# PSUM bank assignment in the expert loop (partial-sum rotation and hidden-layer transposes) and the layer-norm inverse square root

A Trainium2 kernel in raw Bass, reviewed for correctness before it was run.

## The reference

~~~python
import math
import jax, jax.numpy as jnp
from jax import lax
import numpy as np
D_MODEL = 1024
BATCH = 1
SEQ = 256
DEPTH = 1
DEC_BATCH = 8
DEC_SEQ = 1
PAST_LEN = 2048
PAGE_SIZE = 128
D_CONV = D_MODEL
CONV_W = 3
D_SSM = D_MODEL
SSM_H = 16
SSM_GROUPS = D_SSM // SSM_H
STATE_N = 64
DT_MIN = 0.001
DT_MAX = 0.1
N_EXPERTS = 64
TOP_K = 8
N_ROUTE_GROUPS = 8
TOPK_GROUPS = 4
D_EXPERT = 256
D_SHARED = 256
ROUTED_SCALE = 2.5
LN_EPS = 1e-5
ALPHA = (2.0 * DEPTH) ** 0.25
BETA = (8.0 * DEPTH) ** -0.25
D_IN = 3 * D_CONV + D_SSM + 2 * D_MODEL
kernel_name = "hybrid_shortconv_s5_moe_decode_step"
F32 = jnp.float32
def layer_norm(x, g, b):
    xf = x.astype(F32)
    mu = jnp.mean(xf, axis=-1, keepdims=True)
    var = jnp.mean(jnp.square(xf - mu), axis=-1, keepdims=True)
    y = (xf - mu) * lax.rsqrt(var + LN_EPS) * g.astype(F32) + b.astype(F32)
    return y.astype(x.dtype)
def short_conv(u, prev, w):
    L = u.shape[1]
    full = jnp.concatenate([prev.astype(u.dtype), u], axis=1)
    y = full[:, 0:L] * w[0]
    for k in range(1, CONV_W):
        y = y + full[:, k:k + L] * w[k]
    return y, full[:, L:]
def ssm_discretize(a_re, a_im, log_dt):
    dt = jnp.exp(log_dt.astype(F32))[:, None]
    ar = a_re.astype(F32)
    ai = a_im.astype(F32)
    mag = jnp.exp(ar * dt)
    lr = mag * jnp.cos(ai * dt)
    li = mag * jnp.sin(ai * dt)
    den = ar * ar + ai * ai
    fr = ((lr - 1.0) * ar + li * ai) / den
    fi = (li * ar - (lr - 1.0) * ai) / den
    return lr, li, fr, fi
def ssm_combine(e1, e2):
    a1r, a1i, b1r, b1i = e1
    a2r, a2i, b2r, b2i = e2
    return (a2r * a1r - a2i * a1i,
            a2r * a1i + a2i * a1r,
            a2r * b1r - a2i * b1i + b2r,
            a2r * b1i + a2i * b1r + b2i)
def ssm_branch(u, h0r, h0i, a_re, a_im, log_dt, b_re, b_im, c_re, c_im, d_skip):
    bsz, L, _ = u.shape
    uf = u.astype(F32)
    ug = uf.reshape(bsz, L, SSM_GROUPS, SSM_H)
    lr, li, fr, fi = ssm_discretize(a_re, a_im, log_dt)
    br = b_re.astype(F32)
    bi = b_im.astype(F32)
    bbr = fr[..., None] * br - fi[..., None] * bi
    bbi = fr[..., None] * bi + fi[..., None] * br
    xr = jnp.einsum('blgh,gnh->blgn', ug, bbr)
    xi = jnp.einsum('blgh,gnh->blgn', ug, bbi)
    h0r = h0r.astype(F32)
    h0i = h0i.astype(F32)
    xr = xr.at[:, 0].add(lr * h0r - li * h0i)
    xi = xi.at[:, 0].add(lr * h0i + li * h0r)
    ar = jnp.broadcast_to(lr, (1, L) + lr.shape)
    ai = jnp.broadcast_to(li, (1, L) + li.shape)
    _, _, hr, hi = lax.associative_scan(ssm_combine, (ar, ai, xr, xi), axis=1)
    y = (jnp.einsum('blgn,ghn->blgh', hr, c_re.astype(F32))
         - jnp.einsum('blgn,ghn->blgh', hi, c_im.astype(F32)))
    y = y.reshape(bsz, L, D_SSM) + d_skip.astype(F32) * uf
    return y, hr[:, -1], hi[:, -1]
def moe_ffn(x, w_router, router_bias, w_gate, w_up, w_down, ws_gate, ws_up, ws_down):
    bsz, L, D = x.shape
    t = x.reshape(-1, D)
    scores = jax.nn.sigmoid(t.astype(F32) @ w_router.astype(F32))
    biased = scores + router_bias.astype(F32)
    grp = biased.reshape(-1, N_ROUTE_GROUPS, N_EXPERTS // N_ROUTE_GROUPS)
    grp_score = jnp.sum(lax.top_k(grp, 2)[0], axis=-1)
    _, gidx = lax.top_k(grp_score, TOPK_GROUPS)
    gmask = jnp.sum(jax.nn.one_hot(gidx, N_ROUTE_GROUPS, dtype=F32), axis=-2)
    emask = jnp.repeat(gmask, N_EXPERTS // N_ROUTE_GROUPS, axis=-1)
    _, eidx = lax.top_k(jnp.where(emask > 0, biased, -jnp.inf), TOP_K)
    w = jnp.take_along_axis(scores, eidx, axis=-1)
    w = w / jnp.sum(w, axis=-1, keepdims=True) * ROUTED_SCALE
    comb = jnp.sum(jax.nn.one_hot(eidx, N_EXPERTS, dtype=F32) * w[..., None], axis=-2)
    h = jax.nn.silu(jnp.einsum('td,edf->tef', t, w_gate)) * jnp.einsum('td,edf->tef', t, w_up)
    routed = jnp.einsum('tef,efd->td', h * comb[..., None].astype(h.dtype), w_down)
    shared = (jax.nn.silu(t @ ws_gate) * (t @ ws_up)) @ ws_down
    return (routed + shared).reshape(bsz, L, D)
def hybrid_layer(x, conv_prev, h0r, h0i, p):
    split_at = [D_CONV, 2 * D_CONV, 3 * D_CONV, 3 * D_CONV + D_SSM, 3 * D_CONV + D_SSM + D_MODEL]
    proj = x @ p['w_in'] + p['b_in']
    bg, cg, xc, us, ga, gb = jnp.split(proj, split_at, axis=-1)
    conv_out, conv_new = short_conv(cg * xc, conv_prev, p['conv_w'])
    ya = (bg * conv_out) @ p['w_conv_out']
    ys, hr, hi = ssm_branch(us, h0r, h0i, p['a_re'], p['a_im'], p['log_dt'],
                            p['ssm_b_re'], p['ssm_b_im'], p['ssm_c_re'], p['ssm_c_im'], p['ssm_d'])
    z = jax.nn.gelu(ys).astype(x.dtype)
    glu = z * jax.nn.sigmoid(z @ p['w_glu'] + p['b_glu'])
    yb = glu @ p['w_ssm_out']
    m = jax.nn.sigmoid(ga) * ya + jax.nn.sigmoid(gb) * yb
    x = layer_norm(ALPHA * x + m @ p['w_o'], p['ln1_g'], p['ln1_b'])
    f = moe_ffn(x, p['w_router'], p['router_bias'], p['w_gate'], p['w_up'], p['w_down'],
                p['ws_gate'], p['ws_up'], p['ws_down'])
    x = layer_norm(ALPHA * x + f, p['ln2_g'], p['ln2_b'])
    return x, conv_new, hr, hi
def run_trunk(x, conv_st, re_st, im_st, params):
    convs, res, ims = [], [], []
    for l in range(DEPTH):
        p = {k: v[l] for k, v in params.items()}
        x, c, r, i = hybrid_layer(x, conv_st[l], re_st[l], im_st[l], p)
        convs.append(c)
        res.append(r)
        ims.append(i)
    return x, jnp.stack(convs), jnp.stack(res), jnp.stack(ims)
def setup_inputs(seed: int = 0) -> dict:
    key = jax.random.key(seed)
    ks = jax.random.split(key, 33)
    nrm = lambda k, s, sc: jax.random.normal(k, s, F32) * sc
    L_ = DEPTH
    n_idx = jnp.arange(STATE_N, dtype=F32)
    return {
        'x_prompt': nrm(ks[0], (BATCH, SEQ, D_MODEL), 1.0),
        'x_sample': nrm(ks[1], (DEC_BATCH, DEC_SEQ, D_MODEL), 1.0),
        'state_conv': nrm(ks[2], (L_, DEC_BATCH, CONV_W - 1, D_CONV), 0.5),
        'state_ssm_re': nrm(ks[3], (L_, DEC_BATCH, SSM_GROUPS, STATE_N), 0.5),
        'state_ssm_im': nrm(ks[4], (L_, DEC_BATCH, SSM_GROUPS, STATE_N), 0.5),
        'w_in': nrm(ks[5], (L_, D_MODEL, D_IN), D_MODEL ** -0.5),
        'b_in': nrm(ks[6], (L_, D_IN), 0.02),
        'conv_w': nrm(ks[7], (L_, CONV_W, D_CONV), CONV_W ** -0.5),
        'w_conv_out': nrm(ks[8], (L_, D_CONV, D_MODEL), D_CONV ** -0.5),
        'a_re': -0.5 * jnp.exp(nrm(ks[9], (L_, SSM_GROUPS, STATE_N), 0.01)),
        'a_im': math.pi * n_idx + nrm(ks[10], (L_, SSM_GROUPS, STATE_N), 0.01),
        'log_dt': jax.random.uniform(ks[11], (L_, SSM_GROUPS), F32, math.log(DT_MIN), math.log(DT_MAX)),
        'ssm_b_re': nrm(ks[12], (L_, SSM_GROUPS, STATE_N, SSM_H), (2.0 * SSM_H) ** -0.5),
        'ssm_b_im': nrm(ks[13], (L_, SSM_GROUPS, STATE_N, SSM_H), (2.0 * SSM_H) ** -0.5),
        'ssm_c_re': nrm(ks[14], (L_, SSM_GROUPS, SSM_H, STATE_N), STATE_N ** -0.5),
        'ssm_c_im': nrm(ks[15], (L_, SSM_GROUPS, SSM_H, STATE_N), STATE_N ** -0.5),
        'ssm_d': nrm(ks[16], (L_, D_SSM), 1.0),
        'w_glu': nrm(ks[17], (L_, D_SSM, D_SSM), D_SSM ** -0.5),
        'b_glu': nrm(ks[18], (L_, D_SSM), 0.02),
        'w_ssm_out': nrm(ks[19], (L_, D_SSM, D_MODEL), D_SSM ** -0.5),
        'w_o': nrm(ks[20], (L_, D_MODEL, D_MODEL), BETA * D_MODEL ** -0.5),
        'ln1_g': 1.0 + nrm(ks[21], (L_, D_MODEL), 0.02),
        'ln1_b': nrm(ks[22], (L_, D_MODEL), 0.02),
        'w_router': nrm(ks[23], (L_, D_MODEL, N_EXPERTS), D_MODEL ** -0.5),
        'router_bias': nrm(ks[24], (L_, N_EXPERTS), 0.01),
        'w_gate': nrm(ks[25], (L_, N_EXPERTS, D_MODEL, D_EXPERT), D_MODEL ** -0.5),
        'w_up': nrm(ks[26], (L_, N_EXPERTS, D_MODEL, D_EXPERT), D_MODEL ** -0.5),
        'w_down': nrm(ks[27], (L_, N_EXPERTS, D_EXPERT, D_MODEL), BETA * D_EXPERT ** -0.5),
        'ws_gate': nrm(ks[28], (L_, D_MODEL, D_SHARED), D_MODEL ** -0.5),
        'ws_up': nrm(ks[29], (L_, D_MODEL, D_SHARED), D_MODEL ** -0.5),
        'ws_down': nrm(ks[30], (L_, D_SHARED, D_MODEL), BETA * D_SHARED ** -0.5),
        'ln2_g': 1.0 + nrm(ks[31], (L_, D_MODEL), 0.02),
        'ln2_b': nrm(ks[32], (L_, D_MODEL), 0.02),
    }
def reference(x_prompt, x_sample, state_conv, state_ssm_re, state_ssm_im,
              w_in, b_in, conv_w, w_conv_out, a_re, a_im, log_dt,
              ssm_b_re, ssm_b_im, ssm_c_re, ssm_c_im, ssm_d, w_glu, b_glu, w_ssm_out, w_o,
              ln1_g, ln1_b, w_router, router_bias, w_gate, w_up, w_down,
              ws_gate, ws_up, ws_down, ln2_g, ln2_b):
    params = {
        'w_in': w_in, 'b_in': b_in, 'conv_w': conv_w, 'w_conv_out': w_conv_out,
        'a_re': a_re, 'a_im': a_im, 'log_dt': log_dt,
        'ssm_b_re': ssm_b_re, 'ssm_b_im': ssm_b_im, 'ssm_c_re': ssm_c_re, 'ssm_c_im': ssm_c_im,
        'ssm_d': ssm_d, 'w_glu': w_glu, 'b_glu': b_glu, 'w_ssm_out': w_ssm_out, 'w_o': w_o,
        'ln1_g': ln1_g, 'ln1_b': ln1_b, 'w_router': w_router, 'router_bias': router_bias,
        'w_gate': w_gate, 'w_up': w_up, 'w_down': w_down,
        'ws_gate': ws_gate, 'ws_up': ws_up, 'ws_down': ws_down,
        'ln2_g': ln2_g, 'ln2_b': ln2_b,
    }
    bsz = x_prompt.shape[0]
    zero_conv = jnp.zeros((DEPTH, bsz, CONV_W - 1, D_CONV), x_prompt.dtype)
    zero_ssm = jnp.zeros((DEPTH, bsz, SSM_GROUPS, STATE_N), F32)
    y_prompt, conv_p, re_p, im_p = run_trunk(x_prompt, zero_conv, zero_ssm, zero_ssm, params)
    y_sample, conv_s, re_s, im_s = run_trunk(x_sample, state_conv, state_ssm_re, state_ssm_im, params)
    return (y_prompt, y_sample, conv_p, re_p, im_p, conv_s, re_s, im_s)
_drawn_inputs = setup_inputs
def setup_inputs(seed=0):
    import zlib
    import numpy as np
    out = dict(_drawn_inputs(seed))
    spreads = {}
    factors = {'a_re': 8.0, 'b_glu': 7.341, 'ln2_g': 2.892, 'ln2_b': 2.741}
    for name, (base, spread) in spreads.items():
        noise = np.random.default_rng([zlib.crc32(name.encode()), seed]).standard_normal(out[name].shape)
        drawn = base * np.exp(spread * noise) if base else spread * noise
        out[name] = __import__('jax').numpy.asarray(drawn.astype(out[name].dtype))
    for name, factor in factors.items():
        out[name] = (out[name] * factor).astype(out[name].dtype)
    return out
~~~

## The kernel before

This version passed the check below.

Parts that the change does not touch are left out, as marked.

~~~python
from contextlib import ExitStack
import numpy as np
import concourse.bass as bass
from concourse import mybir
ALU = mybir.AluOpType
ACT = mybir.ActivationFunctionType
AX = mybir.AxisListType
F32 = mybir.dt.float32
I32 = mybir.dt.int32
BF16 = mybir.dt.bfloat16
P = 128
D = 1024
KC = D // P
LP = 256
NS = 8
T = LP + NS
G, H, N = 64, 16, 64
NT = G * N // P
PB = P // 32
SEG = 64
NSEG = LP // SEG
SS = NS // NSEG
ROW = SEG + SS
HC = KC // 2
E = 64
F = 256
FC = F // P
TOPK, RG, TOPG = 8, 8, 4
EG = E // RG
ROUTED_SCALE = 2.5
EPS = 1e-5
ALPHA = 2.0 ** 0.25
TC = 3
US, CG, XC, BG, GA, GB, CONV, GLU, SSM, OUT = (i * KC for i in range(10))
STRIPS = 10 * KC
RING = 4
UNIT = 2
UNITS = NT // UNIT
TURN_AT = 5
X_FROM = CG + 3
Y_AFTER = [34, 35, 37, 38, 40, 41, 43, 44]
V_BIN = 0
V_BGLU = V_BIN + 6 * KC
V_CW = V_BGLU + KC
V_D = V_CW + 3 * KC
V_LN = V_D + KC
V_ARE = V_LN + 4 * KC
V_AIM = V_ARE + NT
V_LDT = V_AIM + NT
V_RB = V_LDT + NT
NV = V_RB + E
EXP_C = [1.0 / 5040, 1.0 / 720, 1.0 / 120, 1.0 / 24, 1.0 / 6, 0.5, 1.0, 1.0]
LN2_HI, LN2_LO = 0.693359375, -2.12194440e-4
PI2_A, PI2_B, PI2_C = 6.28125, 1.9350051879882812e-03, 3.0199159819567e-07
MAGIC = 12582912.0
GONE = -1e30
class Steps:
    def __init__(self, eng, sem):
        self.eng, self.sem, self.n = eng, sem, 0
    def did(self, ins):
        ins.then_inc(self.sem, 1)
        self.n += 1
        return self.n
    def settle(self):
        self.eng.wait_ge(self.sem, self.n)
def build(nc, x_t, w_front, vecs, b_sm, c_sm, h0, conv_state, w_router, w_gu, w_dn,
          o_y, o_conv_p, o_conv_s, o_ssm_p, o_ssm_s):
    with ExitStack() as ctx:
        def sb(name, shape, dt=F32):
            return ctx.enter_context(nc.sbuf_tensor(name, shape, dt))
        def sem(name):
            return ctx.enter_context(nc.semaphore(name))
        def carve(flat, *shapes):
            at, out = 0, []
            for shape in shapes:
                n = int(np.prod(shape))
                names = "abcd"[:len(shape)]
                v = flat[:, at:at + n].rearrange(f"p ({' '.join(names)}) -> p {' '.join(names)}", **{m: k for m, k in zip(names, shape)})
                out.append(v)
                at += n
            assert at <= flat.shape[1], (at, flat.shape)
            return out
        SL = 64
        SLOTS = 4
        PAIRS = E // 2
        BIG = float(1 << 20)
        GU_BANK = 0
        SUM_BANKS = (1, 4, 5)
        MEAN_BANK, SQUARE_BANK = (4, 7), (7, 2)
        SHARED_BANKS = (7, 6, 2, 3)
        LAST_BANKS = (1, 2, 3, 6, 0, 4, 5, 1)
        vec = sb("vec", [P, NV])
        ident = sb("ident", [P, P])
        ones = sb("ones", [P, P])
        tri = sb("tri", [P, P])
        tri16 = sb("tri16", [P, P], BF16)
        ones16 = sb("ones16", [P, P], BF16)
        mu = sb("mu", [P, 3, T])
        sml = sb("sml", [P, 24, NT])
        cst = sb("cst", [P, KC, 2, NS])
        rounds = sb("rounds", [P, 2], I32)
        idx = sb("idx", [P, 2], mybir.dt.uint32)
        xT = sb("xT", [P, KC, T])
        us = sb("us", [P, KC, T])
        cgb = sb("cgb", [P, KC, T])
        xcb = sb("xcb", [P, KC, T])
        bgb = sb("bgb", [P, KC, T])
        ring = sb("ring", [P, RING, KC, P])
        low = sb("low", [P, 6 * D])
        high = sb("high", [P, 2 * NT * T + 4096 + 2 * NT * SEG + NT * ROW + 2 * NT * 32 + 2 * NT * NS])
        b_in_sm, bb, bT = carve(low[:], (2, NT, 32), (2, NT, 32), (2, KC, P))
        c_re_neg = low[:, 5 * D:6 * D].rearrange("p (t h) -> p t h", h=32)
        gab, gbb = carve(low[:], (KC, T), (KC, T))
        xt, prod, cosT, sinT, decay, cS, h0s = carve(
            high[:], (2, NSEG, NT, ROW), (2, 4, UNIT * LP), (NT, SEG), (NT, SEG), (NT, ROW), (2, NT, 32), (2, NT, NS))
        x_rows, xg, y_flat = carve(low[:], (2, D), (2, KC, P), (2 * D,))
        y_terms, = carve(y_flat.bitcast(BF16)[:, 0:3 * D], (3, D))
        hT, sil = carve(x_rows.rearrange("p u d -> p (u d)"), (FC, T), (FC, T))
        hT_sl, h_sl, sil_sl = carve(mu[:].rearrange("p a t -> p (a t)"), (FC, 2 * SL), (F,), (F,))
        gu_ring, dn_ring, y_rest, _, gu_4 = carve(high[:], (SLOTS, KC, 2 * F), (SLOTS, FC, D), (D,), (64,), (KC, 2 * F))
        wr = y_rest[:, 0:KC * E].rearrange("p (k e) -> p k e", k=KC)
        xrow = [y_flat[:, 0:D], y_flat[:, D:2 * D], y_rest]
        scores, rt, top8, cmp, before, scores_t = carve(
            xg.rearrange("p u k s -> p (u k s)"),
            (TC, E), (5, TC, E), (TC, RG, 8), (TC, RG, RG), (RG, RG), (TC * P,))
        gu_5, = carve(ring[:].rearrange("p s k m -> p (s k m)"), (KC, 2 * F))
        dn_4, = carve(bgb[:].rearrange("p k t -> p (k t)"), (FC, D))
        dn_5, = carve(us[:].rearrange("p k t -> p (k t)"), (FC, D))
        gu = [gu_ring[:, i] for i in range(SLOTS)] + [gu_4, gu_5]
        dn = [dn_ring[:, i] for i in range(SLOTS)] + [dn_4, dn_5]
        val_flat, pos, s_flat, iota, pk_flat, small, group, token_no, sw_flat = carve(
            xT[:].rearrange("p k t -> p (k t)"), (TC * E * 3,), (TC, E), (2 * TC * SL,), (SL,), (TC * E,), (64,), (3, TC, RG), (T,), (T,))
        val, = carve(val_flat.bitcast(BF16), (TC, E, 2, 3))
        S, = carve(s_flat.bitcast(BF16), (2, TC, 2 * SL))
# ... lines 135 to 142 left out
        x_dram = nc.dram_tensor("x_rows_dram", [T, D], F32, kind="Internal").ap()
        tokid = small[:, 0:TC]
        router_bias = sml[0:E, 23, 0:1]
        psum = ctx.enter_context(nc.psum_tensor("banks", [P, 8, 512], F32))
        Y_BANK = (4, 7)
# ... lines 148 to 186 left out
        var_ready = sem("var_ready")
        std_ready = sem("std_ready")
        x1_ready = sem("x1_ready")
        logits_ready = sem("logits_ready")
# ... lines 191 to 232 left out
        h_turned = sem("h_turned")
        hT_ready = sem("hT_ready")
        numbers_ready = sem("token_numbers_ready")
        sw_ready = sem("sw_ready")
        combined = sem("combined")
        added = sem("added")
        y_ready = sem("y_ready")
        stored = sem("stored")
# ... lines 241 to 252 left out
        with nc.Block() as block:
            PER_ROUND = PAIRS // 2
            TURNS = PER_ROUND - 1
            MOST = PER_ROUND * (T // SL) + PER_ROUND - 1
# ... lines 257 to 330 left out
            def _(pool):
# ... lines 332 to 334 left out
                st.settle()
                pool.affine_select(out=ident[:], in_=ones[:], pattern=[[-1, P]], compare_op=ALU.is_equal,
                                   fill=0.0, base=0, channel_multiplier=1).then_inc(ident_ready, 1)
                pool.affine_select(out=tri[:], in_=ones[:], pattern=[[1, P]], compare_op=ALU.is_gt,
# ... lines 339 to 354 left out
                pool.wait_ge(strips_done, STRIPS)
                pool.affine_select(out=before, in_=ones[:, 0:RG * RG].rearrange("p (g h) -> p g h", g=RG), pattern=[[1, RG], [-1, RG]],
                                   compare_op=ALU.is_gt, fill=0.0, base=0, channel_multiplier=0).then_inc(before_ready, 1)
                pool.memset(x_rows, 0.0).then_inc(gathers_cleared, 1)
                for b in range(2):
                    pool.wait_ge(bank_free[b], STRIPS // 2)
                pool.iota(iota, pattern=[[1, SL]], base=0, channel_multiplier=0, allow_small_or_imprecise_dtypes=True).then_inc(iotas_ready, 1)
                pool.iota(tokid, pattern=[[P, TC]], base=1, channel_multiplier=1, allow_small_or_imprecise_dtypes=True).then_inc(iotas_ready, 1)
                pool.iota(token_no, pattern=[[1, T]], base=1, channel_multiplier=0, allow_small_or_imprecise_dtypes=True).then_inc(numbers_ready, 1)
# ... lines 364 to 382 left out
            def _(act):
                act.wait_ge(before_ready, 1)
                act.activation(tri16[:], tri[:], ACT.Copy).then_inc(tri_ready, 1)
                act.wait_ge(angles_ready, 1)
                act.activation(sml[:, 8:10], sml[:, 8:10], ACT.Sin).then_inc(sines_ready, 1)
                act.wait_ge(s_vec, 16)
                def projected(n, out, func):
                    act.wait_ge(strips_done, n + 1)
                    act.activation(out[:, n % KC], psum[:, 5 + n % 2, 0:T], func,
                                   bias=vec[:, V_BIN + n:V_BIN + n + 1]).then_inc(bank_free[n % 2], 1)
                for n in range(US, TURN_AT):
                    projected(n, us, ACT.Identity)
                act.wait_ge(bt_turned, 1)
                for r in range(2):
                    act.activation(bT[:, r].rearrange("p (a c) s -> p a (c s)", a=2), psum[:, 2 * r:2 * r + 2, :], ACT.Copy).then_inc(bt_ready, 1)
                for n in range(TURN_AT, CG):
                    projected(n, us, ACT.Identity)
                for n in range(CG, XC):
                    projected(n, cgb, ACT.Identity)
                for n in range(XC, BG):
                    projected(n, xcb, ACT.Identity)
                for n in range(BG, GA):
                    projected(n, bgb, ACT.Identity)
                for n in range(GA, GB):
                    projected(n, gab, ACT.Sigmoid)
                for n in range(GB, CONV):
                    projected(n, gbb, ACT.Sigmoid)
                act.wait_ge(y_used, KC)
                act.activation(us[:], us[:], ACT.Gelu_apprx_tanh).then_inc(z_ready, 1)
                for n in range(GLU, SSM):
                    act.wait_ge(strips_done, n + 1)
                    act.activation(xcb[:, n % KC], psum[:, 5 + n % 2, 0:T], ACT.Sigmoid,
                                   bias=vec[:, V_BGLU + n % KC:V_BGLU + n % KC + 1]).then_inc(bank_free[n % 2], 1)
                def squares(nth, src):
                    for n in range(KC):
                        act.wait_ge(centered, nth * KC + n + 1)
                        act.activation(sq[:, n], src[:, n], ACT.Square).then_inc(squared, 1)
                    act.wait_ge(var_ready, nth + 1)
                    act.activation(mu[:, 1], mu[:, 1], ACT.Sqrt).then_inc(std_ready, 1)
                squares(0, r_)
                act.activation(sml[0:1, 22, 0:1], ones[0:1, 0:1], ACT.Sigmoid)
                act.wait_ge(bias_out, 1)
                act.activation(router_bias, psum[0:E, 1, 0:1], ACT.Copy).then_inc(bias_ready, 1)
                act.wait_ge(scores_cleared, 1)
                act.wait_ge(bias_ready, 1)
                act.wait_ge(logits_scaled, 1)
                act.activation(scores_t[0:E, 0:T], logits_t[0:E], ACT.Sigmoid, bias=router_bias).then_inc(scores_ready, 1)
                for n in range(KC):
                    act.wait_ge(x1_scaled, n + 1)
                    act.activation(x1[:, n], x1[:, n], ACT.Identity, bias=vec[:, V_LN + KC + n:V_LN + KC + n + 1]).then_inc(x1_ready, 1)
                for c in range(TC):
                    act.wait_ge(xrow_turned, c + 1)
                    act.activation(xrow[c][0:tok[c]], psum[0:tok[c], 2 * (c % 2):2 * (c % 2) + 2].rearrange("p b f -> p (b f)"), ACT.Copy).then_inc(xrow_ready, 1)
                act.wait_ge(logits_ready, 1)
                for n in range(KC):
                    act.wait_ge(x1_ready, n + 1)
                    act.activation(acc[:, n], x1[:, n], ACT.Copy, scale=ALPHA).then_inc(acc_ready, 1)
                turns = n_turns(act)
                def rows_in(u, it):
                    act.wait_ge(turned, it)
                    act.activation(xg[:, u].rearrange("p (b k) s -> p b (k s)", b=2), psum[:, 2:4], ACT.Copy).then_inc(xg_ready, 1)
                rows_in(0, 1)
                def visit(it, u, first=False, last=False):
                    act.wait_ge(gu_done, it + 1)
                    if not first:
                        act.wait_ge(hx_ready, it)
                    act.activation(sil_sl, psum[:, GU_BANK, 0:F], ACT.Silu).then_inc(silu_done, 1)
                    act.wait_ge(h_turned, it + 1)
                    act.activation(hT_sl.rearrange("p f s -> p (f s)"), psum[:, 7, 0:FC * 2 * SL], ACT.Copy).then_inc(hT_ready, 1)
                    if not last:
                        rows_in(1 - u, it + 2)
                    act.wait_ge(dn_done, it + 1)
                    act.wait_ge(gain_ready, it + 1)
                    act.activation(y_terms[:, 0], psum[:, 4:6].rearrange("p b f -> p (b f)"), ACT.Copy, scale=gain[:, u]).then_inc(first_term, 1)
                    act.wait_ge(rest_ready, it + 1)
                    act.activation(y_terms[:, 1], y_rest, ACT.Copy).then_inc(second_term, 1)
                visit(0, 0, first=True)
                with act.Fori(0, turns) as q:
                    for u in (1, 0):
                        visit(q * 2 + (2 - u), u)
                act.wait_ge(shared_gu, 2 * FC)
                for f in range(FC):
                    act.activation(sil[:, f], psum[:, SHARED_BANKS[f], 0:T], ACT.Silu).then_inc(shared_silu, 1)
                visit(turns * 2 + 1, 1, last=True)
                squares(1, acc)
                for n in range(KC):
                    act.wait_ge(y_scaled, n + 1)
                    act.activation(x1[:, n], x1[:, n], ACT.Identity, bias=vec[:, V_LN + 3 * KC + n:V_LN + 3 * KC + n + 1]).then_inc(y_ready, 1)
            @block.vector
            def _(dve):
                st = Steps(dve, dve_own)
                def do(ins):
                    st.did(ins)
                    st.settle()
                V = vec
                a_re, a_im, ldt = (V[:, c:c + NT] for c in (V_ARE, V_AIM, V_LDT))
                S_ = [sml[:, i] for i in range(24)]
                dt_, ard, aid, mag, lr, li, fr, fi = S_[0:8]
                sin_, cos_, t0, t1, t2, t3 = S_[8:14]
                def exp(out, x):
# ... lines 483 to 512 left out
                do(dve.tensor_tensor(t0, t0, t1, ALU.add))
                do(dve.reciprocal(t0, t0))
                do(dve.tensor_scalar(t1, lr, -1.0, None, ALU.add))
                do(dve.tensor_tensor(t2, t1, a_re, ALU.mult))
# ... lines 517 to 666 left out
                    skip_added(c_)
                for b in range(2):
                    dve.wait_ge(bank_free[b], CONV // 2)
                for n in range(CONV, GLU):
                    dve.wait_ge(strips_done, n + 1)
                    dve.tensor_tensor(bgb[:, n % KC], psum[:, 5 + n % 2, 0:T], gab[:, n % KC], ALU.mult).then_inc(bank_free[n % 2], 1)
                dve.wait_ge(z_ready, 1)
                dve.wait_ge(conv_stored, 16 * 3)
                for n in range(GLU, SSM):
                    dve.wait_ge(bank_free[n % 2], n // 2 + 1)
                    dve.tensor_tensor(cgb[:, n % KC], us[:, n % KC], xcb[:, n % KC], ALU.mult).then_inc(glu_ready, 1)
                for n in range(SSM, OUT):
                    c_ = n % KC
                    dve.wait_ge(strips_done, n + 1)
                    dve.tensor_tensor(gbb[:, c_], psum[:, 5 + n % 2, 0:T], gbb[:, c_], ALU.mult).then_inc(bank_free[n % 2], 1)
                    dve.wait_ge(bank_free[n % 2], n // 2 + 1)
                    dve.tensor_tensor(bgb[:, c_], gbb[:, c_], bgb[:, c_], ALU.add).then_inc(m_ready, 1)
                for n in range(OUT, STRIPS):
                    dve.wait_ge(strips_done, n + 1)
                    dve.scalar_tensor_tensor(xcb[:, n % KC], xT[:, n % KC], ALPHA, psum[:, 5 + n % 2, 0:T], ALU.mult, ALU.add).then_inc(bank_free[n % 2], 1)
                for b in range(2):
                    dve.wait_ge(bank_free[b], STRIPS // 2)
                def norm(nth, src, meanwhile=None):
                    dve.wait_ge(stat_out, 2 * nth + 1)
                    for n in range(KC):
                        dve.scalar_tensor_tensor(src[:, n], psum[:, MEAN_BANK[nth], 0:T], -1.0 / D, src[:, n], ALU.mult, ALU.add).then_inc(centered, 1)
                    if meanwhile is not None:
                        meanwhile()
                    dve.wait_ge(centered, KC * (nth + 1))
                    dve.wait_ge(stat_out, 2 * nth + 2)
                    do(dve.tensor_scalar(mu[:, 0], psum[:, SQUARE_BANK[nth], 0:T], 1.0 / D, EPS, ALU.mult, ALU.add))
                    do(dve.reciprocal(mu[:, 1], mu[:, 0]))
                    dve.sem_inc(var_ready, 1)
                    dve.wait_ge(std_ready, nth + 1)
                    do(dve.scalar_tensor_tensor(mu[:, 2], mu[:, 1], -0.5, mu[:, 0], ALU.mult, ALU.mult))
                    do(dve.tensor_tensor(mu[:, 2], mu[:, 2], mu[:, 1], ALU.mult))
                    do(dve.scalar_tensor_tensor(mu[:, 0], mu[:, 2], 1.5, mu[:, 1], ALU.add, ALU.mult))
                biased, masked, left, picked, wts = (rt[:, i] for i in range(5))
                gs, rank, cnt = (group[:, i] for i in range(3))
                total, cm, over = small[:, 30:33], small[:, 33:34], small[:, 34:38]
                def constants():
                    dve.memset(scores_t, 0.5).then_inc(scores_cleared, 1)
                    dve.wait_ge(iotas_ready, 2)
                    st.did(dve.memset(pk, 0.0))
                    st.did(dve.tensor_copy(val[:, :, :, 1, 0], tokid[:, 0:1].rearrange("p (c o) -> p c o", o=1).broadcast_to([P, TC, E])))
                    st.did(dve.memset(val[:, :, :, 1, 2], 0.0))
                    for c in range(TC):
                        st.did(dve.memset(val[:, c, :, 1, 1], float(P * c)))
                norm(0, r_, meanwhile=constants)
                dve.wait_ge(logits_ready, 1)
                dve.tensor_tensor(logits_t[0:E], psum[0:E, 0, 0:T], mu[0:E, 0], ALU.mult).then_inc(logits_scaled, 1)
                for n in range(KC):
                    dve.scalar_tensor_tensor(x1[:, n], r_[:, n], vec[:, V_LN + n:V_LN + n + 1], mu[:, 0], ALU.mult, ALU.mult).then_inc(x1_scaled, 1)
                dve.wait_ge(scores_turned, 1)
                scores_in = psum[:, 5, 0:TC * E].rearrange("p (c e) -> p c e", c=TC)
                rb = vec[:, V_RB:V_RB + E].rearrange("p (o e) -> p o e", o=1).broadcast_to([P, TC, E])
                st.did(dve.tensor_copy(scores, scores_in))
                do(dve.tensor_tensor(biased, scores_in, rb, ALU.add))
                for c in range(TC):
                    for g in range(RG):
                        st.did(dve.max(top8[:, c, g], biased[:, c, g * EG:g * EG + EG]))
                st.settle()
                dve.wait_ge(before_ready, 2)
                do(dve.tensor_tensor(gs, top8[:, :, :, 0], top8[:, :, :, 1], ALU.add))
                me = gs.rearrange("p c (g o) -> p c g o", o=1).broadcast_to([P, TC, RG, RG])
                other = gs.rearrange("p c (o g) -> p c o g", o=1).broadcast_to([P, TC, RG, RG])
                earlier = before.rearrange("p (o g) h -> p o g h", o=1).broadcast_to([P, TC, RG, RG])
                do(dve.tensor_tensor(cmp, other, me, ALU.is_equal))
                do(dve.tensor_tensor(cmp, cmp, earlier, ALU.mult))
# ... lines 736 to 755 left out
                do(dve.tensor_reduce(total, wts, AX.X, ALU.add))
                do(dve.reciprocal(total, total))
                do(dve.tensor_scalar(total, total, ROUTED_SCALE, None, ALU.mult))
                dve.wait_ge(counted, 1)
                do(dve.tensor_tensor(pos, psum[:, 6, 0:TC * E].rearrange("p (c e) -> p c e", c=TC), left, ALU.add))
                do(dve.tensor_reduce(cm, psum[:, 6, TC * E:TC * E + E], AX.X, ALU.max))
                def select(u, pair, nth):
                    p2 = pos[:, :, bass.ds(pair * 2, 2)]
                    dve.tensor_tensor(S[:, u].rearrange("p c (j s) -> p c j s", j=2),
                                      iota.rearrange("p (c j s) -> p c j s", c=1, j=1).broadcast_to([P, TC, 2, SL]),
                                      p2.rearrange("p c (j s) -> p c j s", s=1).broadcast_to([P, TC, 2, SL]), ALU.is_equal).then_inc(select_ready, 1)
                    dve.wait_ge(select_ready, nth)
                    dve.tensor_scalar(p2, p2, -float(SL), None, ALU.add).then_inc(shifted, 1)
                def number(u, base):
                    dve.wait_ge(dve_idx, base + 2)
# ... lines 771 to 773 left out
                def indices(u, base):
                    for j in range(2):
                        h = slice(SL * j, SL * j + SL)
                        dve.tensor_reduce(meta[h, u], psum[h, 6, 6 * j:6 * j + 6].rearrange("p (q v) -> p q v", q=2), AX.X, ALU.add).then_inc(dve_idx, 1)
                    number(u, base)
                for u in range(2):
                    select(u, u, u + 1)
                for u in range(2):
                    dve.wait_ge(selected, u + 1)
                    for j in range(2):
                        h = slice(SL * j, SL * j + SL)
                        dve.tensor_reduce(meta[h, u, 1:2], psum[h, 6, 3 * j:3 * j + 3], AX.X, ALU.add).then_inc(dve_idx, 1)
                    number(u, 3 * u)
                for i in range(4):
                    st.did(dve.tensor_scalar(over[:, i:i + 1], cm, float(SL * (i + 1)), None, ALU.is_gt))
                st.settle()
                do(dve.tensor_reduce(cm, over, AX.X, ALU.add))
                st.did(dve.tensor_scalar(rounds[:, 0:1], cm, float(PER_ROUND), float(TURNS), ALU.mult, ALU.add))
                do(dve.tensor_scalar(rounds[:, 1:2], cm, float(PER_ROUND), float(TURNS - 1), ALU.mult, ALU.add))
                dve.sem_inc(lists_ready, 1)
                do(dve.tensor_tensor(wts, wts, total.rearrange("p (c o) -> p c o", o=1).broadcast_to([P, TC, E]), ALU.mult))
                for term in range(2):
                    do(dve.tensor_copy(val[:, :, :, 0, term], wts))
                    do(dve.tensor_tensor(wts, wts, val[:, :, :, 0, term], ALU.subtract))
                do(dve.tensor_copy(val[:, :, :, 0, 2], wts))
                dve.sem_inc(weights_ready, 1)
                for u in range(2):
                    dve.wait_ge(weights_out, u + 1)
                    for j in range(2):
                        h = slice(SL * j, SL * j + SL)
                        dve.tensor_reduce(meta[h, u, 0:1], psum[h, 6, 3 * j:3 * j + 3], AX.X, ALU.add).then_inc(weights_read, 1)
                turns = n_turns(dve)
                dve.wait_ge(numbers_ready, 1)
                dve.wait_ge(acc_ready, KC)
                dve.wait_ge(weights_read, 4)
                dve.sem_inc(added, 1)
                def add(n, first, bank):
                    dve.wait_ge(combined, first + (n + 1))
                    dve.tensor_tensor(acc[:, n], acc[:, n], psum[:, bank, 0:T], ALU.add).then_inc(added, 1)
                def visit(it, u, before=None, last=False):
                    dve.wait_ge(idx_ready, it + 1)
                    dve.tensor_scalar(sw[:, u], token_no, meta[:, u, 1:2], None, ALU.is_equal).then_inc(sw_ready, 1)
                    dve.tensor_copy(gain[:, u], meta[:, u, 0:1]).then_inc(gain_ready, 1)
                    if not last:
                        dve.wait_ge(selected, it + 1)
                        dve.wait_ge(shifted, it + 2)
                        select(u, (it + 2) % PAIRS, it + 3)
                    if before is not None:
                        dve.wait_ge(added, before + 1)
                        for n in range(2):
                            add(n, before, SUM_BANKS[n % 3])
                    dve.wait_ge(silu_done, it + 1)
                    dve.tensor_tensor(h_sl, sil_sl, psum[:, GU_BANK, F:2 * F], ALU.mult).then_inc(hx_ready, 1)
                    if before is not None:
                        for n in range(2, KC):
                            add(n, before, SUM_BANKS[n % 3])
                    if not last:
                        dve.wait_ge(selected, it + 3)
                        dve.wait_ge(turned, it + 1)
                        dve.wait_ge(sw_ready, it + 1)
                        dve.wait_ge(gain_ready, it + 1)
                        indices(u, it * 3 + 6)
                    dve.wait_ge(first_term, it + 1)
                    dve.scalar_tensor_tensor(y_rest, psum[:, 4:6].rearrange("p b f -> p (b f)"), gain[:, u], y_terms[:, 0], ALU.mult, ALU.subtract).then_inc(rest_ready, 1)
                    dve.wait_ge(rest_ready, it + 1)
                    dve.wait_ge(second_term, it + 1)
                    dve.tensor_tensor(y_terms[:, 2], y_rest, y_terms[:, 1], ALU.subtract).then_inc(y_split, 1)
                visit(0, 0)
                with dve.Fori(0, turns) as q:
                    for u in (1, 0):
                        visit(q * 2 + (2 - u), u, before=q * (2 * KC) + KC * (1 - u))
                for f in range(FC):
                    dve.wait_ge(shared_silu, f + 1)
                    dve.wait_ge(shared_gu, FC + f + 1)
                    dve.tensor_tensor(hT[:, f], sil[:, f], psum[:, SHARED_BANKS[FC + f], 0:T], ALU.mult).then_inc(shared_h, 1)
                visit(turns * 2 + 1, 1, before=turns * (2 * KC), last=True)
                last = dve.snap(turns * (2 * KC) + KC)
                dve.wait_ge(added, last + 1)
                for n in range(KC):
                    add(n, last, LAST_BANKS[n])
                dve.wait_ge(added, last + (KC + 1))
                norm(1, acc)
                for n in range(KC):
                    dve.scalar_tensor_tensor(x1[:, n], acc[:, n], vec[:, V_LN + 2 * KC + n:V_LN + 2 * KC + n + 1], mu[:, 0], ALU.mult, ALU.mult).then_inc(y_scaled, 1)
            @block.tensor
            def _(pe):
                pe.wait_ge(s_x, 16)
# ... lines 861 to 897 left out
                for n in range(US, CG):
                    if n == TURN_AT:
                        pe.wait_ge(ident_ready, 1)
                        pe.wait_ge(bb_ready, 1)
                        for r in range(2):
                            for c in range(KC):
                                ins = pe.transpose(psum[:, 2 * r + c // 4, (c % 4) * P:(c % 4) * P + P],
                                                   bb[:, r, PB * c:PB * c + PB].rearrange("p t c -> p (t c)"), ident[:])
                        ins.then_inc(bt_turned, 1)
                    strip(n, xT)
# ... lines 908 to 951 left out
                def turn_scores():
                    pe.wait_ge(scores_ready, 1)
                    for c in range(TC):
                        ins = pe.transpose(psum[:, 5, c * E:c * E + E], scores_t[0:E, c * P:c * P + P], ident[0:E, 0:E])
                    ins.then_inc(scores_turned, 1)
                def shared_in(f):
# ... lines 958 to 961 left out
                for c in range(TC):
                    if c == 2:
                        pe.wait_ge(xrow_ready, 1)
                    for k in range(KC):
                        if c == 0:
                            pe.wait_ge(x1_ready, k + 1)
                        ins = pe.transpose(psum[0:tok[c], 2 * (c % 2) + k // 4, (k % 4) * P:(k % 4) * P + P], x1[:, k, c * P:c * P + tok[c]], ident[:])
                    ins.then_inc(xrow_turned, 1)
                pe.wait_ge(tri_ready, 1)
# ... lines 971 to 976 left out
                    for c in range(TC):
                        ins = pe.matmul(psum[:, 6, 0:6], S[:, u, c], val[:, c, u * 2:u * 2 + 2, q], start=(c == 0), stop=(c == TC - 1))
                    ins.then_inc(out, 1)
                def select(u, pair):
                    for c in range(TC):
                        ins = pe.matmul(psum[:, 6, 0:12], S[:, u, c], val[:, c, bass.ds(pair * 2, 2)].rearrange("p e q v -> p (e q v)"), start=(c == 0), stop=(c == TC - 1))
                    ins.then_inc(selected, 1)
                def turn(u):
                    for k in range(KC):
                        ins = pe.transpose(psum[:, 2 + k // 4, (k % 4) * P:(k % 4) * P + P], x_rows[:, u, k * P:k * P + P], ident[:])
                    ins.then_inc(turned, 1)
                for u in range(2):
                    pe.wait_ge(select_ready, u + 1)
                    if u:
                        pe.wait_ge(idx_ready, u)
                    select_part(u, 1, selected)
                pe.wait_ge(weights_ready, 1)
                pe.wait_ge(idx_ready, 2)
                for u in range(2):
                    pe.wait_ge(weights_read, 2 * u)
                    select_part(u, 0, weights_out)
                pe.wait_ge(xrow_ready, TC)
                pe.wait_ge(gathered[0], 16)
                turn(0)
                turns = n_turns(pe)
                def combine_chunk(n, u, bank, shared=False):
                    for term in range(3):
                        ins = pe.matmul(psum[:, bank, 0:T], y_terms[:, term, n * P:n * P + P], sw[:, u], start=(term == 0 and not shared), stop=(term == 2))
                    ins.then_inc(combined, 1)
                def combine(u, first):
                    for n in range(KC):
                        if n > 2:
                            pe.wait_ge(added, first + (n - 1))
                        combine_chunk(n, u, SUM_BANKS[n % 3])
                def shared_down(n):
                    for f in range(FC):
                        pe.matmul(psum[:, LAST_BANKS[n], 0:T], dn[4][:, f, n * P:n * P + P], hT[:, f], start=(f == 0), stop=False)
                def visit(it, u, slots, loaded, before=None, gathers=None):
                    pe.wait_ge(xg_ready, it + 1)
                    for j in range(2):
                        pe.wait_ge(gu_in[slots[j]], loaded[j])
                    for k in range(KC):
                        for j in range(2):
                            ins = pe.matmul(psum[SL * j:SL * j + SL, GU_BANK, :], xg[:, u, k, SL * j:SL * j + SL], gu[slots[j]][:, k],
                                            start=(k == 0), stop=(k == KC - 1))
                    ins.then_inc(gu_done, 1)
                    if before is not None:
                        pe.wait_ge(y_split, it)
                        pe.wait_ge(sw_ready, it)
                        combine(1 - u, before)
                    pe.wait_ge(hx_ready, it + 1)
                    for f in range(FC):
                        ins = pe.transpose(psum[:, 7, f * P:f * P + P], h_sl[:, f * P:f * P + P], ident[:])
                    ins.then_inc(h_turned, 1)
                    if gathers is not None:
                        pe.wait_ge(gathered[1 - u], gathers)
                        turn(1 - u)
                        pe.wait_ge(select_ready, it + 3)
                        pe.wait_ge(idx_ready, it + 2)
                        pe.wait_ge(weights_read, 4)
                        select(u, (it + 2) % PAIRS)
                    if gathers is None:
                        pe.wait_ge(shared_h, FC)
                        pe.wait_ge(dn_in[4], 32)
                        shared_down(1)
                        shared_down(2)
                    for j in range(2):
                        pe.wait_ge(dn_in[slots[j]], loaded[j])
                    pe.wait_ge(hT_ready, it + 1)
                    if before is not None:
                        pe.wait_ge(added, before + (KC + 1))
                    for h in range(2):
                        for f in range(FC):
                            for j in range(2):
                                ins = pe.matmul(psum[SL * j:SL * j + SL, 4 + h, :], hT_sl[:, f, SL * j:SL * j + SL],
                                                dn[slots[j]][:, f, h * 512:h * 512 + 512], start=(f == 0), stop=(f == FC - 1))
                    ins.then_inc(dn_done, 1)
                visit(0, 0, (4, 5), (16, 16), gathers=16)
                with pe.Fori(0, turns) as q:
                    n = q * 16 + 16
                    visit(q * 2 + 1, 1, (0, 1), (n, n), before=q * (2 * KC), gathers=q * 16 + 32)
                    visit(q * 2 + 2, 0, (2, 3), (n, n), before=q * (2 * KC) + KC, gathers=q * 16 + 32)
                n = pe.snap(turns * 16 + 16)
                pairs = pe.snap(turns * 2 + 2)
# ... lines 1061 to 1063 left out
                pe.wait_ge(idx_ready, pairs + 1)
                for f in range(2 * FC):
                    shared_in(f)
                visit(turns * 2 + 1, 1, (0, 1), (n, n), before=turns * (2 * KC))
                def sum_of_layer(k):
                    pe.wait_ge(added, last + (k + 2))
                    return column_sum(k, acc, MEAN_BANK[1])
                for n in (3, 4, 0):
# ... lines 1072 to 1074 left out
                for n in range(KC):
                    if n in (3, 4):
                        shared_down(n + 2)
                    if n == 5:
                        pe.wait_ge(added, last + 2)
                        shared_down(7)
                    combine_chunk(n, 1, LAST_BANKS[n], shared=True)
                    if n > 1:
                        sum_of_layer(n - 2)
# ... lines 1084 to 1086 left out
def kernel(x_prompt, x_sample, state_conv, state_ssm_re, state_ssm_im,
# ... lines 1088 to 1126 left out
    def experts_out(w, n):
        return a(w).reshape(n, FC, P, D).transpose(0, 2, 1, 3).reshape(n, P, FC * D)
    arrays = {
        "x_t": x.T.reshape(KC, P, T).transpose(1, 0, 2),
# ... lines 1131 to 1143 left out
    for name in arrays:
        arrays[name] = np.ascontiguousarray(arrays[name])
        args[name] = nc.dram_tensor(name, arrays[name].shape, F32, kind="ExternalInput").ap()
    for name, shape in outs.items():
        args[name] = nc.dram_tensor(name, shape, F32, kind="ExternalOutput").ap()
# ... lines 1149 to 1159 left out
~~~

## The change

The change deepens the rotation of banks that receive the combined expert outputs from three to four, so the tensor engine can run one chunk further ahead of the vector engine's additions. Bank 7 becomes free for this because the transposed hidden activations now go into the gate/up bank, whose contents have been consumed by then. In both layer norms, one scalar-engine `Abs_reciprocal_sqrt` replaces a vector reciprocal followed by a square root; the Newton step stays.

~~~diff
--- before.py
+++ after.py
@@ -84,9 +84,10 @@
         SLOTS = 4
         PAIRS = E // 2
         BIG = float(1 << 20)
         GU_BANK = 0
-        SUM_BANKS = (1, 4, 5)
+        SUM_BANKS = (1, 7, 4, 5)
+        SUMS = len(SUM_BANKS)
         MEAN_BANK, SQUARE_BANK = (4, 7), (7, 2)
         SHARED_BANKS = (7, 6, 2, 3)
         LAST_BANKS = (1, 2, 3, 6, 0, 4, 5, 1)
         vec = sb("vec", [P, NV])
@@ -417,9 +418,9 @@
                     for n in range(KC):
                         act.wait_ge(centered, nth * KC + n + 1)
                         act.activation(sq[:, n], src[:, n], ACT.Square).then_inc(squared, 1)
                     act.wait_ge(var_ready, nth + 1)
-                    act.activation(mu[:, 1], mu[:, 1], ACT.Sqrt).then_inc(std_ready, 1)
+                    act.activation(mu[:, 1], mu[:, 0], ACT.Abs_reciprocal_sqrt).then_inc(std_ready, 1)
                 squares(0, r_)
                 act.activation(sml[0:1, 22, 0:1], ones[0:1, 0:1], ACT.Sigmoid)
                 act.wait_ge(bias_out, 1)
                 act.activation(router_bias, psum[0:E, 1, 0:1], ACT.Copy).then_inc(bias_ready, 1)
@@ -447,9 +448,9 @@
                     if not first:
                         act.wait_ge(hx_ready, it)
                     act.activation(sil_sl, psum[:, GU_BANK, 0:F], ACT.Silu).then_inc(silu_done, 1)
                     act.wait_ge(h_turned, it + 1)
-                    act.activation(hT_sl.rearrange("p f s -> p (f s)"), psum[:, 7, 0:FC * 2 * SL], ACT.Copy).then_inc(hT_ready, 1)
+                    act.activation(hT_sl.rearrange("p f s -> p (f s)"), psum[:, GU_BANK, 0:FC * 2 * SL], ACT.Copy).then_inc(hT_ready, 1)
                     if not last:
                         rows_in(1 - u, it + 2)
                     act.wait_ge(dn_done, it + 1)
                     act.wait_ge(gain_ready, it + 1)
@@ -694,9 +695,8 @@
                         meanwhile()
                     dve.wait_ge(centered, KC * (nth + 1))
                     dve.wait_ge(stat_out, 2 * nth + 2)
                     do(dve.tensor_scalar(mu[:, 0], psum[:, SQUARE_BANK[nth], 0:T], 1.0 / D, EPS, ALU.mult, ALU.add))
-                    do(dve.reciprocal(mu[:, 1], mu[:, 0]))
                     dve.sem_inc(var_ready, 1)
                     dve.wait_ge(std_ready, nth + 1)
                     do(dve.scalar_tensor_tensor(mu[:, 2], mu[:, 1], -0.5, mu[:, 0], ALU.mult, ALU.mult))
                     do(dve.tensor_tensor(mu[:, 2], mu[:, 2], mu[:, 1], ALU.mult))
@@ -820,14 +820,14 @@
                         select(u, (it + 2) % PAIRS, it + 3)
                     if before is not None:
                         dve.wait_ge(added, before + 1)
                         for n in range(2):
-                            add(n, before, SUM_BANKS[n % 3])
+                            add(n, before, SUM_BANKS[n % SUMS])
                     dve.wait_ge(silu_done, it + 1)
                     dve.tensor_tensor(h_sl, sil_sl, psum[:, GU_BANK, F:2 * F], ALU.mult).then_inc(hx_ready, 1)
                     if before is not None:
                         for n in range(2, KC):
-                            add(n, before, SUM_BANKS[n % 3])
+                            add(n, before, SUM_BANKS[n % SUMS])
                     if not last:
                         dve.wait_ge(selected, it + 3)
                         dve.wait_ge(turned, it + 1)
                         dve.wait_ge(sw_ready, it + 1)
@@ -1004,11 +1004,11 @@
                         ins = pe.matmul(psum[:, bank, 0:T], y_terms[:, term, n * P:n * P + P], sw[:, u], start=(term == 0 and not shared), stop=(term == 2))
                     ins.then_inc(combined, 1)
                 def combine(u, first):
                     for n in range(KC):
-                        if n > 2:
-                            pe.wait_ge(added, first + (n - 1))
-                        combine_chunk(n, u, SUM_BANKS[n % 3])
+                        if n >= SUMS:
+                            pe.wait_ge(added, first + (n - SUMS + 2))
+                        combine_chunk(n, u, SUM_BANKS[n % SUMS])
                 def shared_down(n):
                     for f in range(FC):
                         pe.matmul(psum[:, LAST_BANKS[n], 0:T], dn[4][:, f, n * P:n * P + P], hT[:, f], start=(f == 0), stop=False)
                 def visit(it, u, slots, loaded, before=None, gathers=None):
@@ -1025,9 +1025,9 @@
                         pe.wait_ge(sw_ready, it)
                         combine(1 - u, before)
                     pe.wait_ge(hx_ready, it + 1)
                     for f in range(FC):
-                        ins = pe.transpose(psum[:, 7, f * P:f * P + P], h_sl[:, f * P:f * P + P], ident[:])
+                        ins = pe.transpose(psum[:, GU_BANK, f * P:f * P + P], h_sl[:, f * P:f * P + P], ident[:])
                     ins.then_inc(h_turned, 1)
                     if gathers is not None:
                         pe.wait_ge(gathered[1 - u], gathers)
                         turn(1 - u)
~~~

## The check

The check is the build for the chip, then a run in the instruction-level simulator with its race detector on. The run must end, and the outputs must be finite and agree with the reference within bounds. The ways it can end:

A. it passes
B. a data race: two accesses to the same memory (SBUF, PSUM or DRAM) that nothing orders, a PSUM bank conflict among them
C. a semaphore race: a wait that different increments can meet, or an increment or clear that is not ordered with a wait and can change what the wait sees
D. deadlock or hang: instructions wait on each other for ever, whether the build finds the cycle, the simulator stops, or the run times out
E. NaN or inf turns up in an output or on the way
F. wrong values: finite, but they differ from the reference by more than the check allows
G. a read of memory that was never written or still holds another tile's data, or an access out of bounds
H. the build refuses the kernel: no space, an operand or instruction that the hardware rules do not allow, or a check of the builder such as low-precision accumulation
I. the chip stops the program with an error

## The review, before the run

**Transposes in `GU_BANK` (bank 0).** The tensor engine writes them after `pe.wait_ge(hx_ready, it + 1)`. The product behind `hx_ready` waited for `silu_done`, so both readers of the gate/up result are finished. The scalar engine reads them out into `hT_sl` after `h_turned`. The next gate/up matmul, and the later `shared_down(4)` into bank 0, come after `pe.wait_ge(hT_ready, it + 1)`. Each gate/up group starts with `start=(k == 0)`, so old written-bits do no harm. Safe.

**Rotation counts.** `added` starts at 1, so chunk m of a combine is added once the count reaches first + m + 2. Chunk n reuses the bank of chunk n − 4 and waits for first + (n − 4 + 2), which is exact: n=4 waits for first+2 and n=7 for first+5. Both sides index with `n % SUMS`.

**Progress.** The vector engine adds chunks 0 and 1, then needs `silu_done`. That depends on `gu_done`, which is issued before the combine, so there is no cycle.

**Between visits.** `pe.wait_ge(added, before + (KC + 1))` drains all eight additions before the down projection writes banks 4 and 5. The next combine's write to bank 7 is therefore ordered after the previous combine's reads. Banks 4 and 5 are protected on entry by `pe.wait_ge(y_split, it)`.

**Other users of bank 7.** `SQUARE_BANK[0]` is read by the vector engine in the first norm, well before the loop. `MEAN_BANK[1]` comes after the last visit has drained. The remaining user from the loop on is `SHARED_BANKS = (7, 6, 2, 3)`.

**Shared expert against the last combine: least trust.** After the loop the tensor engine runs `shared_in(f)` for four f, leaving the first shared gate half in bank 7. It then enters `visit(turns * 2 + 1, 1, ...)`. The scalar engine reads bank 7 in `act.activation(sil[:, f], psum[:, SHARED_BANKS[f], 0:T], ACT.Silu)` with f=0, after `shared_gu` reaches 4.

In the old code the last visit first touched bank 7 with the h transposes, behind `hx_ready`. That edge covered the read: shared Silu, then `silu_done`, then the vector product, then `hx_ready`. The new code writes bank 7 earlier, in chunk n=1 of `combine`, before the `hx_ready` wait.

With it = 2·turns+1, the waits between `shared_in(3)` and that write are:
- `xg_ready` ≥ 2·turns+2, already supplied by `rows_in` in visit 2·turns.
- `gu_in[0]` and `gu_in[1]`, which are weight loads.
- `y_split` ≥ 2·turns+1, supplied at the end of visit 2·turns.
- `sw_ready` ≥ 2·turns+1, also supplied in visit 2·turns.

On both the scalar and vector engines, all of these signals precede the shared-expert code. Chunk 1 has no `added` wait because 1 < `SUMS`; the first such wait is at n=4. `shared_silu` is awaited only by the vector engine, and `shared_h` is awaited by the tensor engine only after the combine. Nothing orders the Silu read of bank 7 before the matmul write.

The gate/up matmuls lie between the two accesses, so the values may well come out right in time order. A detector that follows semaphore edges still has an unordered read and write of columns 0 to 263. The Trainium skill's "PSUM — Partial Sum Buffer" page says the hardware does not arbitrate such accesses to one bank and that software must guard them.

**Norm.** `mu[:, 0]` is settled by `do(...)` before `dve.sem_inc(var_ready, 1)`. The vector engine overwrites it only after `std_ready`. In the second norm the scalar write to `mu[:, 1]` overlays `h_sl` and a little of `sil_sl`. Their last readers are ordered through `hx_ready` and `h_turned`. The value equals sqrt(1/v) as before, and the Newton step corrects table error. The remaining doubt is whether the builder and simulator accept this function.

Chances: A 9%, B 81%, C 1%, D 1%, E 1%, F 2%, G 1%, H 4%, I 0%.

Forecast: B

## The result

The version failed with a data race.

~~~text
PsumBankConflict: PSUM bank conflict (core 0): PE WRITE(banks) and the earlier Activation READ(banks) both use PSUM bank 7, partitions 0-31, and nothing orders them: the earlier instruction is Activation instruction #249 and engine PE is only synchronized with Activation instructions through #248. Two engines may not access one 2048-byte PSUM bank within the same 32-partition quadrant at the same time, reads included and whether or not their bytes overlap (here partitions 0-127 on Activation and 0-127 on PE): the bank is one single-ported RAM per partition and the hardware does not arbitrate. On trn2 the NEFF runs to completion and NRT reports TRAINIUM_NC_ERROR_TYPE_PSUM_COLLISION (NRT_EXEC_COMPLETED_WITH_ERR, code 1004), a colliding read can return corrupted data and a colliding Activation or DVE write is mostly dropped; measured for every pairing of a PE write, an Activation read or write and a DVE read or write in one block, clean across quadrants and across banks. Order the two with a semaphore wait, or put them on different banks. (neuron-cc's scheduler fences such pairs, in a pass concourse does not run; Tile serializes the accesses to each PSUM bank.)
Prior Instruction I-728 : ACT Activation wait:S[shared_gu]>=4 out=[dt.float32@low_set+528:[[6144, 128], [1, 264]]] in=[dt.float32@banks_set+3584:[[4096, 128], [1, 264]], 0, 1, 0] func=ActivationFunctionType.Silu  update:S[shared_silu]++1
Current Instruction I-3527 :  PE Matmult out=[dt.float32@banks_set+3584:[[4096, 128], [1, 264]]] in=[dt.bfloat16@xT_set+3616:[[4224, 128], [1, 264]], dt.bfloat16@low_set+8320:[[12288, 128], [1, 128]]] start_tensor_calc=True stop_tensor_calc=False tile_size=(128, 128) tile_position=(0, 0) 
~~~

## The repair

A later version passed the same check. Against the failing version:

~~~diff
--- before.py
+++ after.py
@@ -1017,18 +1017,20 @@
                         pe.wait_ge(gu_in[slots[j]], loaded[j])
                     for k in range(KC):
                         for j in range(2):
                             ins = pe.matmul(psum[SL * j:SL * j + SL, GU_BANK, :], xg[:, u, k, SL * j:SL * j + SL], gu[slots[j]][:, k],
                                             start=(k == 0), stop=(k == KC - 1))
                     ins.then_inc(gu_done, 1)
                     if before is not None:
                         pe.wait_ge(y_split, it)
                         pe.wait_ge(sw_ready, it)
+                        if gathers is None:
+                            pe.wait_ge(shared_silu, FC)
                         combine(1 - u, before)
                     pe.wait_ge(hx_ready, it + 1)
                     for f in range(FC):
                         ins = pe.transpose(psum[:, GU_BANK, f * P:f * P + P], h_sl[:, f * P:f * P + P], ident[:])
                     ins.then_inc(h_turned, 1)
                     if gathers is not None:
                         pe.wait_ge(gathered[1 - u], gathers)
                         turn(1 - u)
                         pe.wait_ge(select_ready, it + 3)
~~~

## Why

**The fault.** The change put bank 7 into the rotation: `SUM_BANKS = (1, 7, 4, 5)`. It left `SHARED_BANKS = (7, 6, 2, 3)` alone, so between the loop and the second norm's sums bank 7 has two users.

The tensor engine first runs `shared_in(f)` for four f, which leaves the first gate half of the shared expert in bank 7. It then enters `visit(turns * 2 + 1, 1, (0, 1), (n, n), before=turns * (2 * KC))`, where `combine(1 - u, before)` comes ahead of `pe.wait_ge(hx_ready, it + 1)`. Chunk n=1 of that combine goes to `SUM_BANKS[1]`, bank 7. Before the change it went to bank 4.

The scalar engine reads bank 7 in `act.activation(sil[:, f], psum[:, SHARED_BANKS[f], 0:T], ACT.Silu)` with f=0, after its last in-loop visit.

**The message matches in detail.**
- Both instructions name `banks_set+3584`. With 512 words per bank, 3584 / 512 = 7.
- The Silu writes `low_set+528`. `hT` takes 2 · 264 = 528 words at the start of `low`, so this is `sil[:, 0]`.
- The matmul reads `low_set+8320` as bf16. `y_flat` begins at word 4096, bf16 element 8192, and 8320 − 8192 = 128. That is term 0 of chunk n=1, and `start_tensor_calc=True` agrees.

**Why no edge exists.** Before chunk 1 the tensor engine waits on `xg_ready`, `gu_in`, `y_split` and `sw_ready`. The newest scalar-engine instruction behind these is the `second_term` copy of the visit before, reached through `y_split`. It stands directly before the shared Silu in the scalar engine's code. This fits "only synchronized with Activation instructions through #248" against #249.

Chunks 0 to 3 wait for no addition, because `if n >= SUMS` starts at n=4. Chunk 5, the other user of bank 7, was already ordered. It follows waits on `added` for additions that the vector engine makes only after its `dve.wait_ge(shared_silu, f + 1)`. Chunk 1 was the only exposed write.

The old code first touched bank 7 in this visit with the h transposes, behind `hx_ready`. That chain ran from the shared Silu through `silu_done` and the vector product, so it covered the read. The change moved the first write ahead of that edge.

**The repair.** It adds `pe.wait_ge(shared_silu, FC)` under `if gathers is None:`, before `combine`. The Silu loop increments `shared_silu` once per f, and FC = 256 / 128 = 2. The wait therefore holds chunk 1 back until both reads, bank 7's included, have completed. `gathers is None` holds only in the last visit, so the loop keeps its deeper rotation. No cycle arises, because the Silu needs `shared_gu` and earlier visits' signals, all issued before this point.

This is a real ordering edge, so it cures the race and does not merely silence the checker. A wait for 1 would also cover bank 7, since f=0 is the first increment; not run.

**What could stay.** The repair leaves the four-bank rotation, the transposes in `GU_BANK` and `Abs_reciprocal_sqrt` as they were, and that version passed the check.

**Not settled.** The run stopped at the conflict. It does not show whether the failing version's values would have been wrong, or whether the two accesses would overlap in time.

## On a chip

It could do harm: the Trainium skill's "PSUM — Partial Sum Buffer" page says such accesses are not arbitrated, that the run ends with status 1004 and that colliding reads mostly return wrong data, which here would corrupt the shared expert's gate. Whether the two would really meet in time on a chip is not shown: chunk 0 and, depending on which signal comes last, the gate/up matmuls or the vector subtraction behind `y_split` tend to separate them.

## The review in hindsight

The review was right in letter and cause. The deciding step was listing every remaining user of bank 7 from the loop on and then every wait between `shared_in(3)` and the write. It found that all of those signals "precede the shared-expert code", and it noticed that the old edge through `hx_ready` now comes too late for chunk n=1. The tool named exactly that pair.

There is one small flaw, in the remark on timing: "The gate/up matmuls lie between the two accesses". The Silu starts only once both `shared_gu` and the scalar engine's own previous visit are done. If the latter is the later of the two, the gate/up matmuls may already have finished. The separation is then the vector subtraction behind `y_split` plus chunk 0. `act.wait_ge(shared_gu, 2 * FC)` standing after the loop's last `second_term` copy shows this. It does not affect the forecast.

## What to carry to other kernels

When a PSUM bank gains a new use, list all its other users, including code that runs once after a loop. For each pair, find the semaphore edge that comes before the new first access. An edge that protected the bank's old first access gives nothing to a write placed ahead of that edge's wait. In a rotation, look hardest at the first pass through the banks, which here has no reuse wait of its own.
